# A change to a kernel

A Trainium2 kernel in raw Bass. Each change is traced through the code before it is run; then its result is given, and at the end why.

## The inputs

From the reference program:

~~~python
D_MODEL = 1024
BATCH = 1
SEQ = 512
DEPTH = 2
DEC_BATCH = 8
DEC_SEQ = 8
PAST_LEN = 4096
PAGE_SIZE = 128
N_META = 16
D_MIX = D_MODEL
D_A = D_MIX // 2
D_R = D_MIX - D_A
H_A = 4
DK = D_A // H_A
DV = D_A // H_A
CHUNK = 64
CONV_W = 4
NB_R = 8
BW_R = D_R // NB_R
C_RG = 8.0
D_FF = ((8 * D_MODEL // 3 + 127) // 128) * 128
D_IN = 4 * D_A + 2 * H_A + 2 * D_R
EPS = 1e-6
kernel_name = "hymba_deltanet_rglru_macaron_step"
_drawn_inputs = setup_inputs
def setup_inputs(seed: int = 0) -> dict:
    key = jax.random.key(seed)
    ks = iter(jax.random.split(key, 48))
    f32 = jnp.float32
    def nrm(shape, scale):
        return jax.random.normal(next(ks), shape, f32) * scale
    def gain(shape):
        return 1.0 + nrm(shape, 0.02)
    a_log = jnp.log(jax.random.uniform(next(ks), (DEPTH, H_A), f32, 1.0, 16.0))
    dtv = jnp.exp(jax.random.uniform(next(ks), (DEPTH, H_A), f32, math.log(1e-3), math.log(1e-1)))
    dt_bias = dtv + jnp.log(-jnp.expm1(-dtv))
    a_c = jax.random.uniform(next(ks), (DEPTH, D_R), f32, 0.9, 0.999)
    a_base = a_c ** (1.0 / C_RG)
    lru_lambda = jnp.log(a_base) - jnp.log1p(-a_base)
    return {
        'x_prompt': nrm((BATCH, SEQ, D_MODEL), 1.0),
        'x_sample': nrm((DEC_BATCH, DEC_SEQ, D_MODEL), 1.0),
        'state_delta': nrm((DEPTH, DEC_BATCH, H_A, DK, DV), 0.1),
        'state_delta_conv': nrm((DEPTH, DEC_BATCH, CONV_W - 1, 3 * D_A), 1.0),
        'state_lru': nrm((DEPTH, DEC_BATCH, D_R), 0.5),
        'state_lru_conv': nrm((DEPTH, DEC_BATCH, CONV_W - 1, D_R), 1.0),
        'meta_tokens': nrm((N_META, D_MODEL), 1.0),
        'norm_ffn1': gain((DEPTH, D_MODEL)),
        'w_ffn1_gate': nrm((DEPTH, D_MODEL, D_FF), D_MODEL ** -0.5),
        'w_ffn1_up': nrm((DEPTH, D_MODEL, D_FF), D_MODEL ** -0.5),
        'w_ffn1_down': nrm((DEPTH, D_FF, D_MODEL), D_FF ** -0.5),
        'norm_mix': gain((DEPTH, D_MODEL)),
        'w_in': nrm((DEPTH, D_MODEL, D_IN), D_MODEL ** -0.5),
        'conv_qkv': nrm((DEPTH, CONV_W, 3 * D_A), CONV_W ** -0.5),
        'a_log': a_log,
        'dt_bias': dt_bias,
        'norm_delta_out': gain((DEPTH, DV)),
        'conv_lru_w': nrm((DEPTH, CONV_W, D_R), CONV_W ** -0.5),
        'conv_lru_b': nrm((DEPTH, D_R), 0.01),
        'w_rgate': nrm((DEPTH, NB_R, BW_R, BW_R), BW_R ** -0.5),
        'b_rgate': nrm((DEPTH, D_R), 0.01),
        'w_igate': nrm((DEPTH, NB_R, BW_R, BW_R), BW_R ** -0.5),
        'b_igate': nrm((DEPTH, D_R), 0.01),
        'lru_lambda': lru_lambda,
        'w_out': nrm((DEPTH, D_MIX, D_MODEL), D_MIX ** -0.5),
        'norm_ffn2': gain((DEPTH, D_MODEL)),
        'w_ffn2_gate': nrm((DEPTH, D_MODEL, D_FF), D_MODEL ** -0.5),
        'w_ffn2_up': nrm((DEPTH, D_MODEL, D_FF), D_MODEL ** -0.5),
        'w_ffn2_down': nrm((DEPTH, D_FF, D_MODEL), D_FF ** -0.5),
        'norm_final': gain((D_MODEL,)),
    }
def setup_inputs(seed=0):
    import zlib
    import numpy as np
    out = dict(_drawn_inputs(seed))
    spreads = {}
    factors = {'norm_ffn1': 3.668,
     'norm_delta_out': 20.856,
     'b_rgate': 24.457,
     'b_igate': 8.0,
     'norm_ffn2': 5.239,
     'norm_final': 8.561}
    for name, (base, spread) in spreads.items():
        noise = np.random.default_rng([zlib.crc32(name.encode()), seed]).standard_normal(out[name].shape)
        drawn = base * np.exp(spread * noise) if base else spread * noise
        out[name] = __import__('jax').numpy.asarray(drawn.astype(out[name].dtype))
    for name, factor in factors.items():
        out[name] = (out[name] * factor).astype(out[name].dtype)
    return out
~~~

## The kernel

This version passes the check below. Parts that the changes do not touch are left out, as marked.

~~~python
from contextlib import ExitStack
import numpy as np
import concourse.bass as bass
from concourse import mybir
F32 = mybir.dt.float32
F32R = mybir.dt.float32r
ACT = mybir.ActivationFunctionType
ALU = mybir.AluOpType
P = 128
DEPTH, D, SEQ, N_META = 2, 1024, 512, 16
SEQS, SLEN = 8, 8
TP = N_META + SEQ
TS = SEQS * SLEN
T = TP + TS
HALF = T // 2
KT = D // P
FT = 22
FA, FB = 12, 10
H, DK, DR = 4, 128, 512
TAPS = 4
PAD = TAPS - 1 + TP + SEQS * (TAPS - 1 + SLEN)
CONV = PAD - (TAPS - 1)
SAMP0 = TAPS - 1 + TP
STRIDE = TAPS - 1 + SLEN
SEGS = SEQS
CH = [TS, P, P, P, P, TP - 4 * P]
T0 = [TP, 0, P, 2 * P, 3 * P, 4 * P]
NCH = len(CH)
LEVELS = [[2, 4]] + [[2, 4, 8, 16, 32, 64]] * 4 + [[2, 4, 8]]
SUM_G = (NCH - 1) * H + SEGS * H
EPS = 1e-6
V_NM, V_N2, V_NN, V_CQ, V_CL, V_CB, V_BR, V_BI, V_LAM, V_ALOG, V_DT, V_ON = (
    0, 8, 16, 24, 72, 88, 92, 96, 100, 104, 108, 112)
NV = 113
M_TRI, M_TRIS, M_GT, M_GTS, M_L1T, M_L2, M_L4, M_L8, M_L16, M_L32, M_L64, M_ID, M_ONE = range(13)
N_MASKS, IND = 13, slice(96, 104)
LEVEL_MASK = {2: M_L2, 4: M_L4, 8: M_L8, 16: M_L16, 32: M_L32, 64: M_L64}
U_FFN = 2 * FT + 16
U_MIX = 24
U_OUT = 8
U_LAYER = 2 * U_FFN + U_MIX + U_OUT
B_FFN = (0, U_FFN + U_MIX + U_OUT)
B_MIX = U_FFN
B_OUT = U_FFN + U_MIX
AB_LAYER, AB_FFN, AB_MIX, AB_OUT = 54, (0, 35), 19, 31
CD_LAYER, CD_FFN = 22, (0, 11)
NORMS = 3
SS = KT + 1
SMALL = 5
LRU_A, LRU_D = 5, 11
T_ABS, T_G, T_SS, TOK_D = 3, 21, 22, 26
SP_N = NCH * H + 4
ATANH = [1.0 / (2 * i + 1) for i in range(8, 0, -1)]
def chunk_masks():
    m = np.zeros((N_MASKS, P, P), np.float32)
    r = np.arange(P)
    row, col = r[:, None], r[None, :]
    seg = r // SLEN
    same = seg[:, None] == seg[None, :]
    m[M_TRI] = row <= col
    m[M_TRIS] = (row <= col) & same
    m[M_GT] = row > col
    m[M_GTS] = (row > col) & same
    for s, at in LEVEL_MASK.items():
        m[at] = (row // (2 * s) == col // (2 * s)) & (row % (2 * s) >= s) & (col % (2 * s) < s)
    m[M_L1T] = (row // 2 == col // 2) & (col % 2 == 1) & (row % 2 == 0)
    m[M_ID] = row == col
    m[M_ONE] = 1.0
    m[M_GTS, :, IND] = seg[:, None] == np.arange(SEGS)[None, :]
    return np.ascontiguousarray(m.transpose(1, 0, 2))
def build(nc, I, O):
    ctx = ExitStack()
    def sb(name, shape, dt=F32, stack=ctx):
        return stack.enter_context(nc.sbuf_tensor(name, shape, dt))
    def sem(name):
        return ctx.enter_context(nc.semaphore(name))
    with ctx:
        x = sb("x", [P, KT, T])
        with ExitStack() as st:
            h_hi, h_lo = sb("h_hi", [P, KT, T], F32R, st), sb("h_lo", [P, KT, T], F32R, st)
        with ExitStack() as st:
            y1, attn1, kdec1, vn1, r_s, v_new, o_s, qs = (
                sb(n, [P, H, P], F32, st) for n in ("y1", "attn1", "kdec1", "vn1", "r_s", "v_new", "o_s", "qs"))
            p_c, z_c = (sb(n, [P, H * P // 2], F32, st) for n in ("p_c", "z_c"))
            s0a, s0b = (sb(n, [P, 2, SEQS, P], F32, st) for n in ("s0a", "s0b"))
            s_p = sb("s_p", [P, H, P], F32, st)
        sb("h_room", [P, 2 * KT * T])
        w_raw = sb("w_raw", [P, 2, FA * P])
        w_hi, w_lo = sb("w_hi", [P, 2, FA * P], F32R), sb("w_lo", [P, 2, FA * P], F32R)
        rms, rstd = sb("rms", [P, T]), sb("rstd", [P, T])
        gain0 = sb("gain0", [P, KT])
        vec = sb("vec", [P, NV])
        w_ba = sb("w_ba", [P, KT * 8])
        w_ba_hi, w_ba_lo = sb("w_ba_hi", [P, KT * 8], F32R), sb("w_ba_lo", [P, KT * 8], F32R)
        w_ri = sb("w_ri", [P, 4, 2, P])
        conv_hist = sb("conv_hist", [P, 16, SEQS, TAPS - 1])
        lru_h0 = sb("lru_h0", [P, 4, SEQS])
        conv_new = sb("conv_new", [P, 16, 27])
        lru_new = sb("lru_new", [P, 4, 9])
        mask = sb("mask", [P, N_MASKS, P])
        ones_r = sb("ones_r", [P, P], F32R)
        tok = {n: sb("tok_" + n, [P, NCH, H]) for n in
               ("beta", "g", "nk", "nb", "bk2", "rq", "rq2", "nq", "rk")}
        logit = sb("logit", [P, NCH, 8])
        g_hi, g_lo = sb("g_hi", [P, NCH, H], F32R), sb("g_lo", [P, NCH, H])
        kq_ss = sb("kq_ss", [P, NCH, 8])
        ea = sb("ea", [P, H])
        lam8 = sb("lam8", [P, 8])
        h_start = sb("h_start", [P, SEQS])
        e_g, e_gs, e_gt = sb("e_g", [P, 32]), sb("e_gs", [P, 8]), sb("e_gt", [P, 8])
        g_seg = sb("g_seg", [P, SEGS, H])
        e_last = sb("e_last", [P, SUM_G])
        o_ss, o_ms, o_rms, o_rec, o_fac = (sb(n, [P, H]) for n in ("o_ss", "o_ms", "o_rms", "o_rec", "o_fac"))
        eps = sb("eps", [P, 2])
        with ExitStack() as st:
            mid_hi, mid_lo = (sb(n, [P, FA, T], F32R, st) for n in ("mid_hi", "mid_lo"))
            gate_s, silu_s, prod = (sb(n, [P, 2, T], F32, st) for n in ("gate_s", "silu_s", "prod"))
            up_s = sb("up_s", [P, T], F32, st)
            sq = sb("sq", [P, 2, T], F32, st)
            ss = sb("ss", [P, T], F32, st)
            ss_hi, ss_lo = sb("ss_hi", [P, T], F32R, st), sb("ss_lo", [P, T], F32R, st)
        with ExitStack() as st:
            cp = sb("cp", [P, 2, PAD], F32, st)
            acc = sb("acc", [P, PAD], F32, st)
            with ExitStack() as inner:
                sq_k = sb("sq_k", [P, 4, T], F32, inner)
            em, attn0, nt, z_m, y0 = (sb(n, [P, H, P], F32, st) for n in ("em", "attn0", "nt", "z_m", "y0"))
            sp = {n: sb("sp_" + n, [P, SP_N], F32, st) for n in ("y", "abs", "e", "z", "z2", "p", "out")}
            sb("gap0", [P, KT * T - 3 * PAD - 5 * H * P - 7 * SP_N], F32, st)
            lt = sb("lt", [P, 4, T], F32, st)
            with ExitStack() as inner:
                sq_q = sb("sq_q", [P, 4, T], F32, inner)
            kdec0, vn0 = (sb(n, [P, H, P], F32, st) for n in ("kdec0", "vn0"))
            after_r = sb("after_r", [P, 2, P], F32R, st)
            gr_hi, gr_lo = (sb(n, [P, H, P], F32R, st) for n in ("gr_hi", "gr_lo"))
            sb("gap1", [P, 4 * T - 4 * H * P - 2 * P], F32, st)
            z_s = sb("z_s", [P, 4, T], F32, st)
            x_c = sb("x_c", [P, 3, T], F32, st)
            sb("gap2", [P, T], F32, st)
            kqv = sb("kqv", [P, 12, T], F32, st)
            y_s = sb("y_s", [P, 4, T], F32, st)
        y_c, attn, kdec, vn_s = (y0, y1), (attn0, attn1), (kdec0, kdec1), (vn0, vn1)
        vseg = cp[:, :, :].rearrange("p a t -> p (a t)")[:, 0:SEGS * P].rearrange("p (s d) -> p s d", s=SEGS)
        ks_t = acc[:, 0:4 * TS].rearrange("p (b k t) -> p b k t", b=2, k=2)
        pair = [ctx.enter_context(nc.psum_tensor(f"pair{n}", [P, 2, 512], F32)) for n in "ABCD"]
        PA0, PA1, PB0, PB1, PC0, PC1, PD0, PD1 = (pair[i // 2][:, i % 2, :] for i in range(8))
        w_loaded = [sem("w_loaded0"), sem("w_loaded1")]
        w_hi_done, w_lo_done, unit_done = (sem(n) for n in (
            "w_hi_done", "w_lo_done", "unit_done"))
        silu_done, prod_done, mid_hi_done, mid_done = (sem(n) for n in (
            "silu_done", "prod_done", "mid_hi_done", "mid_done"))
        h_hi_done, h_done, sq_done, ss_step, ss_hi_done, ss_lo_done, ss_done = (sem(n) for n in (
            "h_hi_done", "h_done", "sq_done", "ss_step", "ss_hi_done", "ss_lo_done", "ss_done"))
        rms_done, rstd_done, init_done = (sem(n) for n in (
            "rms_done", "rstd_done", "init_done"))
        x_loaded = [sem(f"x_loaded{k}") for k in range(KT)]
        gain_loaded, mask_loaded, small_loaded, s0a_loaded, s0b_loaded = (sem(n) for n in (
            "gain_loaded", "mask_loaded", "small_loaded", "s0a_loaded", "s0b_loaded"))
        states_out, seqs_out, y_out, y_stored = (sem(n) for n in (
            "states_out", "seqs_out", "y_out", "y_stored"))
        pad_done, conv_step, conv_done, kqv_done = (sem(n) for n in (
            "pad_done", "conv_step", "conv_done", "kqv_done"))
        wba_hi_done, wba_done, lg_done, lg_scaled, logit_done, kq_sq_done, kq_sum_done = (sem(n) for n in (
            "wba_hi_done", "wba_done", "lg_done", "lg_scaled", "logit_done", "kq_sq_done", "kq_sum_done"))
        tok_d, tok_a, gsum_done, gexp_done = (sem(n) for n in (
            "tok_d", "tok_a", "gsum_done", "gexp_done"))
        gelu_done, ri_done, lru_a, lru_d, silu_z_done = (sem(n) for n in (
            "gelu_done", "ri_done", "lru_a", "lru_d", "silu_z_done"))
        grhs_done, dt_done, em_done, emm_done, kq_done = (sem(n) for n in (
            "grhs_done", "dt_done", "em_done", "emm_done", "kq_done"))
        kt_done, vt_done, kdec_done, vscaled_done, nt_done, attn_done = (sem(n) for n in (
            "kt_done", "vt_done", "kdec_done", "vscaled_done", "nt_done", "attn_done"))
        y0_tmp, y0_done, z0_done, z_init, nz_done, p_done, zp_done, z_upd, zt_done, y_upd = (sem(n) for n in (
            "y0_tmp", "y0_done", "z0_done", "z_init", "nz_done", "p_done", "zp_done", "z_upd", "zt_done", "y_upd"))
        ks_done, qs_done, qs_scaled, r_done, zr_done, vnew_done, av_done, kv_done, s_done = (sem(n) for n in (
            "ks_done", "qs_done", "qs_scaled", "r_done", "zr_done", "vnew_done", "av_done", "kv_done", "s_done"))
        o_done, o_sq_done, o_step, o_rms_done, on_done, ot_done, og_done = (sem(n) for n in (
            "o_done", "o_sq_done", "o_step", "o_rms_done", "on_done", "ot_done", "og_done"))
        seg_done, kst_done, kstt_done, vseg_done, segkv_done, seg_s_done = (sem(n) for n in (
            "seg_done", "kst_done", "kstt_done", "vseg_done", "segkv_done", "seg_s_done"))
        oy_hi_done, oy_done = (sem(n) for n in (
            "oy_hi_done", "oy_done"))
        taken = [sem("taken" + n) for n in "ABCD"]
        block = ctx.enter_context(nc.Block())
        def lv(c, k):
            return sum(len(LEVELS[i]) for i in range(c)) + k
        LV = lv(NCH, 0)
        def at(l, c, k, g):
            return l * (2 * LV) + (2 * lv(c, k) + g + 1)
        def bc(ap, n):
            return ap.unsqueeze(2).to_broadcast([ap.shape[0], ap.shape[1], n])
        def bh(ap, n):
            return ap.unsqueeze(1).to_broadcast([ap.shape[0], n, ap.shape[1]])
        def cols(pr):
            return pair[pr][:, :, 0:HALF]
        def tiles(ap):
            return ap.rearrange("p (a t) -> p a t", a=2)
        def seq(ap, n=SEQS):
            return ap.rearrange("p (b t) -> p b t", b=n)
        def samples(buf, first, n):
            return seq(buf[:, SAMP0:PAD])[:, :, first:first + n]
        def xc(c):
            return x_c[:, c % 3, :]
        def head(t, n, m):
            return t[0:n, :, 0:m]
        def bank(b, n, m):
            return b[0:n, 0:H * m].rearrange("p (h m) -> p h m", h=H)
        def lower(ap, s):
            return ap.rearrange("p h (b t) -> p h b t", t=2 * s)[:, :, :, 0:s]
        def packed(b, n, s):
            return b[0:n, 0:H * n // 2].rearrange("p (h b t) -> p h b t", h=H, t=s)
        def tok_e(c, n, after):
            if c == 0:
                return e_gs[0:n, after * H:(after + 1) * H]
            if c == NCH - 1:
                return e_gt[0:n, after * H:(after + 1) * H]
            return e_g[0:n, after * 16 + (c - 1) * H:after * 16 + c * H]
        def seg_state(h, s):
            return (s0a if h < 2 else s0b)[:, h % 2, s, :]
        def turned(c):
            return PB0 if c == NCH - 1 else PA1
        PARTS = ((P, slice(1, 5)), (CH[0], slice(0, 1)), (CH[5], slice(5, 6)))
        @block.sync
        def _(eng):
            for k in range(KT):
                eng.dma_start(x[:, k, :], I["xT"][k]).then_inc(x_loaded[k], 16)
            eng.sem_inc(w_lo_done, 2)
            def load(u, pairs, src, at, n):
                with eng.Fori(0, pairs) as it:
                    for s in range(2):
                        eng.wait_ge(w_lo_done, u + it * 2 + (s + 1))
                        eng.dma_start(w_raw[:, s, 0:n], src[at + it * 2 + s]).then_inc(w_loaded[s], 16)
            def ffn(l, f):
                u = l * U_LAYER + B_FFN[f]
                load(u, FA, I["wgu"], l * (4 * FT) + f * 2 * FT, KT * P)
                load(u + 2 * FA, KT // 2, I["wda"], l * (2 * KT) + f * KT, FA * P)
                load(u + (2 * FA + KT), FB, I["wgu"], l * (4 * FT) + (f * 2 * FT + 2 * FA), KT * P)
                load(u + (2 * FT + KT), KT // 2, I["wdb"], l * (2 * KT) + f * KT, FB * P)
            with eng.Fori(0, DEPTH) as l:
                ffn(l, 0)
                load(l * U_LAYER + B_MIX, U_MIX // 2, I["win"], l * U_MIX, KT * P)
                load(l * U_LAYER + B_OUT, U_OUT // 2, I["wout"], l * U_OUT, KT * P)
                ffn(l, 1)
            for k in range(KT):
                eng.wait_ge(y_out, k + 1)
                eng.dma_start(O["y"][k], x[:, k, :]).then_inc(y_stored, 16)
            eng.wait_ge(y_stored, 16 * KT)
            eng.wait_ge(states_out, DEPTH * 16 * 2)
            eng.wait_ge(seqs_out, DEPTH * 16 * 3)
        @block.gpsimd
        def _(eng):
            count = eng.alloc_register("awaited_count")
            def apart(sem, value):
                eng.reg_mov(count, value)
                eng.wait_ge(mask_loaded, 16)
                eng.wait_ge(sem, count)
            eng.dma_start(gain0[:, :], I["gain0"]).then_inc(gain_loaded, 16)
            eng.dma_start(mask[:, :, :], I["mask"]).then_inc(mask_loaded, 16)
            with eng.Fori(0, DEPTH) as l:
                eng.wait_ge(rstd_done, l * NORMS + 1)
                for dst, name in ((vec[:, :], "vec"), (w_ba[:, :], "wba"), (w_ri[:, :, :, :], "wri"),
                                  (conv_hist[:, :, :, :], "chist"), (lru_h0[:, :, :], "lru0")):
                    eng.dma_start(dst, I[name][l]).then_inc(small_loaded, 16)
                u = l * U_LAYER + B_MIX
                with eng.Fori(0, U_MIX // 2) as it:
                    for s in range(2):
                        eng.wait_ge(w_hi_done, u + it * 2 + (s + 1))
                        eng.tensor_tensor(w_lo[:, s, 0:KT * P], w_raw[:, s, 0:KT * P],
                                          w_hi[:, s, 0:KT * P].bitcast(F32), ALU.subtract).then_inc(w_lo_done, 1)
                apart(kq_sum_done, l + 1)
                eng.tensor_copy(after_r[:, 0, :], mask[:, M_GT, :])
                eng.tensor_copy(after_r[:, 1, :], mask[:, M_GTS, :])
                eng.wait_ge(tok_d, l * TOK_D + T_G)
                def spread(c):
                    n = CH[c]
                    if c:
                        eng.wait_ge(dt_done, l * NCH + c)
                    tri = bh(mask[0:n, M_TRIS if c == 0 else M_TRI, 0:n], H)
                    eng.tensor_tensor(head(gr_hi, n, n), tri, bc(g_hi[0:n, c, :].bitcast(F32), n), ALU.mult)
                    eng.tensor_tensor(head(gr_lo, n, n), tri, bc(g_lo[0:n, c, :], n), ALU.mult).then_inc(grhs_done, 1)
                spread(0)
                apart(unit_done, u + (U_MIX + 2))
                eng.dma_start(s0a[:, :, :, :], I["s0"][l * 2]).then_inc(s0a_loaded, 16)
                eng.dma_start(s0b[:, :, :, :], I["s0"][l * 2 + 1]).then_inc(s0b_loaded, 16)
                spread(1)
                apart(lru_d, l * (4 * LRU_D) + 4 * LRU_D + 1)
                eng.dma_start(O["conv"][l], conv_new[:, :, :]).then_inc(states_out, 16)
                eng.dma_start(O["lru"][l], lru_new[:, :, :]).then_inc(states_out, 16)
                spread(2)
                apart(seg_s_done, l * H + H)
                eng.dma_start(O["ds"][l * 2], s0a[:, :, :, :]).then_inc(seqs_out, 16)
                eng.dma_start(O["ds"][l * 2 + 1], s0b[:, :, :, :]).then_inc(seqs_out, 16)
                for c in range(3, NCH):
                    spread(c)
                apart(s_done, l * NCH + NCH)
                eng.dma_start(O["dp"][l], s_p[:, :, :]).then_inc(seqs_out, 16)
        @block.scalar
        def _(eng):
            eng.sem_inc(unit_done, 2)
            eng.sem_inc(ss_step, 2)
            eng.sem_inc(kqv_done, 1)
            def split(u, s, n):
                eng.wait_ge(w_loaded[s], u * 8 + (16 - 8 * s))
                eng.wait_ge(unit_done, u + 1)
                eng.activation(w_hi[:, s, 0:n], w_raw[:, s, 0:n], ACT.Copy).then_inc(w_hi_done, 1)
            def new_x(m, s, gain, norm):
                eng.wait_ge(ss_step, norm * SS + m + 2)
                eng.activation(sq[:, s, :], x[:, m, :], ACT.Square).then_inc(sq_done, 1)
                eng.activation(h_hi[:, m, :], x[:, m, :], ACT.Copy, scale=gain).then_inc(h_hi_done, 1)
            def root(norm):
                eng.wait_ge(ss_step, norm * SS + (SS + 2))
                eng.activation(ss_hi[:, :], ss[:, :], ACT.Copy).then_inc(ss_hi_done, 1)
                eng.wait_ge(ss_done, norm + 1)
                eng.activation(tiles(rms[:, :]), cols(3), ACT.Sqrt, bias=eps[:, 0:1], scale=1.0 / D).then_inc(rms_done, 1)
            def gate_up(u, ab, tg, n, prev):
                def gate(use, s):
                    eng.wait_ge(taken[s], use + 2)
                    eng.activation(silu_s[:, s, :], gate_s[:, s, :], ACT.Silu).then_inc(silu_done, 1)
                def up(t, k, s):
                    eng.wait_ge(prod_done, t + 1)
                    eng.activation(mid_hi[:, k, :], prod[:, s, :], ACT.Copy).then_inc(mid_hi_done, 1)
                def turn(it, first):
                    v = u + it * 4
                    split(v, 0, KT * P)
                    prev(0) if first else gate(ab + it - 1, 1)
                    split(v + 1, 1, KT * P)
                    prev(1) if first else up(tg + it * 2 - 1, it * 2 - 1, 1)
                    split(v + 2, 0, KT * P)
                    gate(ab + it, 0)
                    split(v + 3, 1, KT * P)
                    up(tg + it * 2, it * 2, 0)
                turn(0, True)
                with eng.Fori(1, n // 2) as it:
                    turn(it, False)
                return lambda i: up(tg + (n - 1), n - 1, 1) if i else gate(ab + (n // 2 - 1), 1)
            def to_x(u, ab, n, norm, gain_col, prev, split_first=True):
                def evac(it, s):
                    if norm is not None:
                        m = it * 2 + s
                        eng.wait_ge(taken[s], ab + it + 2)
                        new_x(m, s, vec[:, bass.ds(gain_col + m, 1)], norm)
                def turn(it, first):
                    for s in range(2):
                        if split_first or s or not first:
                            split(u + it * 2 + s, s, n)
                        prev(s) if first else evac(it - 1, s)
                turn(0, True)
                with eng.Fori(1, KT // 2) as it:
                    turn(it, False)
                return lambda s: evac(KT // 2 - 1, s)
            def ffn(l, f, prev):
                u, ab, tg = l * U_LAYER + B_FFN[f], l * AB_LAYER + AB_FFN[f], l * (2 * FT) + f * FT
                t = gate_up(u, ab, tg, FA, prev)
                t = to_x(u + 2 * FA, ab + FA // 2, FA * P, None, 0, t)
                t = gate_up(u + (2 * FA + KT), ab + (FA // 2 + 4), tg + FA, FB, t)
                eng.wait_ge(small_loaded, l * (16 * SMALL) + 16 * SMALL)
                return to_x(u + (2 * FT + KT), ab + (FT // 2 + 4), FB * P, l * NORMS + (1 + 2 * f), (V_NM, V_NN)[f], t)
            def mix(l, prev):
                u, ab = l * U_LAYER + B_MIX, l * AB_LAYER + AB_MIX
                la, ld = l * (4 * LRU_A), l * (4 * LRU_D)
                def evac_kqv(j):
                    eng.wait_ge(conv_done, l * 16 + j + 1)
                    eng.activation(kqv[:, j, 0:TP], acc[:, 0:TP], ACT.Silu)
                    eng.activation(seq(kqv[:, j, TP:T]),
                                   samples(acc, 0, SLEN), ACT.Silu).then_inc(kqv_done, 1)
                def evac_gate(c):
                    eng.wait_ge(taken[1], ab + (6 + c + 1) + 1)
                    eng.activation(y_s[:, c, :], y_s[:, c, :], ACT.Gelu_apprx_tanh).then_inc(gelu_done, 1)
                def evac_z(c):
                    eng.wait_ge(taken[c % 2], ab + (10 + c // 2 + 1) + 1)
                    eng.activation(z_s[:, c, :], z_s[:, c, :], ACT.Silu).then_inc(silu_z_done, 1)
                def w_ba_high():
                    eng.activation(w_ba_hi[:, :], w_ba[:, :], ACT.Copy).then_inc(wba_hi_done, 1)
                def squares():
                    eng.wait_ge(kqv_done, l * 12 + 13)
                    for j in range(8):
                        eng.activation((sq_k if j < 4 else sq_q)[:, j % 4, :], kqv[:, 4 + j, :], ACT.Square).then_inc(kq_sq_done, 1)
                def tok1():
                    n = l * TOK_D
                    eng.wait_ge(tok_d, n + T_ABS)
                    eng.activation(sp["e"][:, :], sp["abs"][:, :], ACT.Exp, scale=-1.0)
                    eng.activation(ea[:, :], vec[:, V_ALOG:V_ALOG + H], ACT.Exp)
                    eng.activation(tok["beta"][:, :, :], logit[:, :, 0:4], ACT.Sigmoid).then_inc(tok_a, 1)
                def tok2():
                    eng.wait_ge(gsum_done, l + 1)
                    eng.activation(e_g[:, :], PD0[:, 0:32], ACT.Exp)
                    eng.activation(e_gs[0:CH[0], :], PD0[0:CH[0], 32:40], ACT.Exp)
                    eng.activation(e_gt[0:CH[5], :], PD0[0:CH[5], 40:48], ACT.Exp)
                    eng.activation(e_last[:, :], PD0[:, 48:48 + SUM_G], ACT.Exp).then_inc(gexp_done, 1)
                    eng.wait_ge(tok_d, l * TOK_D + T_SS)
                    eng.activation(tok["nk"][:, :, :], kq_ss[:, :, 0:4], ACT.Sqrt, bias=eps[:, 0:1])
                    eng.activation(tok["nq"][:, :, :], kq_ss[:, :, 4:8], ACT.Sqrt, bias=eps[:, 1:2], scale=float(DK)).then_inc(tok_a, 1)
                def lru_gates(c):
                    eng.wait_ge(ri_done, l * 4 + (c + 1))
                    eng.wait_ge(lru_d, ld + c * LRU_D + 1)
                    eng.activation(tiles(lt[:, 1, :]), cols(2), ACT.Sigmoid, bias=vec[:, V_BR + c:V_BR + c + 1]).then_inc(lru_a, 1)
                    eng.activation(tiles(lt[:, 2, :]), cols(3), ACT.Sigmoid, bias=vec[:, V_BI + c:V_BI + c + 1]).then_inc(lru_a, 1)
                def lru_decay(c):
                    eng.wait_ge(lru_a, la + (c * LRU_A + 1))
                    eng.activation(lt[:, 3, :], lt[:, 1, :], ACT.Tanh, scale=lam8[:, c:c + 1]).then_inc(lru_a, 1)
                    eng.activation(lt[:, 1, :], lt[:, 1, :], ACT.Exp, scale=lam8[:, 4 + c:5 + c]).then_inc(lru_a, 1)
                def lru_2(c):
                    eng.wait_ge(lru_d, ld + (c * LRU_D + 3) + 1)
                    eng.activation(lt[:, 0, :], lt[:, 3, :], ACT.Sqrt).then_inc(lru_a, 1)
                def turn(it, first):
                    for s in range(2):
                        split(u + it * 2 + s, s, KT * P)
                        prev(s) if first else evac_kqv(it * 2 - 3 + s)
# ... lines 409 to 468 left out
            def split_o(l):
                eng.wait_ge(og_done, l * NCH + NCH)
                for j in range(4):
                    eng.activation(mid_hi[:, j, :], kqv[:, 8 + j, :], ACT.Copy).then_inc(oy_hi_done, 1)
                eng.wait_ge(seqs_out, l * 48 + 48)
            def decays(l, c):
                n = CH[c]
                eng.wait_ge(dt_done, l * NCH + c + 1)
                eng.activation(head(em, n, n), bank(PB1, n, n), ACT.Exp).then_inc(em_done, 1)
            def first_z(l, c):
                n = CH[c]
                eng.wait_ge(z0_done, l * NCH + c + 1)
                eng.activation(packed(z_c, n, LEVELS[c][0]), lower(bank(PC0, n, n), LEVELS[c][0]), ACT.Copy)
                eng.activation(head(z_m, n, n), bank(PC0, n, n), ACT.Copy).then_inc(z_init, 1)
            def new_y(l, c, k):
                n = CH[c]
                for g in range(2):
                    hs = slice(2 * g, 2 * g + 2)
                    eng.wait_ge(zt_done, at(l, c, k, g))
                    eng.activation(y_c[c % 2][0:n, hs, 0:n], bank((PD0, PD1)[g], n, n)[:, hs], ACT.Copy).then_inc(y_upd, 1)
# ... lines 489 to 502 left out
            def o_squares(l, c):
                n = CH[c]
                eng.wait_ge(o_done, l * NCH + c + 1)
                for h in range(H):
                    ins = eng.activation(qs[0:n, h, :], o_s[0:n, h, :], ACT.Square, accum_out=o_ss[0:n, h:h + 1])
                ins.then_inc(o_sq_done, 1)
            def o_root(l, c):
                n = CH[c]
                eng.wait_ge(o_step, l * (3 * NCH) + (3 * c + 1))
                eng.activation(o_rms[0:n, :], o_ms[0:n, :], ACT.Sqrt, bias=eps[0:n, 0:1]).then_inc(o_rms_done, 1)
            eng.wait_ge(gain_loaded, 16)
            eng.wait_ge(init_done, 1)
            for k in range(KT):
                eng.wait_ge(x_loaded[k], 16)
                new_x(k, k % 2, gain0[:, k:k + 1], 0)
            with eng.Fori(0, DEPTH) as l:
# ... lines 519 to 522 left out
                def behind_out(s, last=t):
                    last(s)
                    if s:
                        root(l * NORMS + 2)
                        eng.wait_ge(states_out, l * (16 * 2) + 16 * 2)
# ... lines 528 to 532 left out
        def _(eng):
            def split(u, s, n):
                eng.wait_ge(w_hi_done, u + 1)
                eng.tensor_tensor(w_lo[:, s, 0:n], w_raw[:, s, 0:n], w_hi[:, s, 0:n].bitcast(F32), ALU.subtract).then_inc(w_lo_done, 1)
            def h_low(m, gain, nh):
                eng.wait_ge(h_hi_done, nh + 1)
                eng.scalar_tensor_tensor(h_lo[:, m, :], x[:, m, :], gain, h_hi[:, m, :].bitcast(F32), ALU.mult, ALU.subtract).then_inc(h_done, 1)
            def new_x(m, s, gain, norm):
                eng.wait_ge(sq_done, norm * KT + m + 1)
                eng.wait_ge(ss_step, norm * SS + m + 3)
                eng.tensor_tensor(ss[:, :], ss[:, :], sq[:, s, :], ALU.add).then_inc(ss_step, 1)
                h_low(m, gain, norm * KT + m)
            def root(norm):
                eng.wait_ge(ss_hi_done, norm + 1)
                eng.tensor_tensor(ss_lo[:, :], ss[:, :], ss_hi[:, :].bitcast(F32), ALU.subtract).then_inc(ss_lo_done, 1)
                eng.wait_ge(rms_done, norm + 1)
                eng.reciprocal(rstd[:, :], rms[:, :]).then_inc(rstd_done, 1)
                eng.wait_ge(rstd_done, norm + 1)
            def gate_up(u, ab, cd, tg, n, prev):
                def gate(v, s):
                    eng.wait_ge(unit_done, v + 3)
                    eng.tensor_tensor(tiles(gate_s[:, s, :]), cols(s), tiles(rstd[:, :]), ALU.mult).then_inc(taken[s], 1)
# ... lines 555 to 577 left out
                def evac(it, s):
                    m = it * 2 + s
                    eng.wait_ge(unit_done, u + m + 3)
                    eng.scalar_tensor_tensor(tiles(x[:, m, :]), cols(s), weight, tiles(x[:, m, :]), ALU.mult, ALU.add).then_inc(taken[s], 1)
                    if norm is not None:
                        eng.wait_ge(taken[s], ab + it + 2)
                        new_x(m, s, vec[:, bass.ds(gain_col + m, 1)], norm)
                def turn(it, first):
                    for s in range(2):
                        if split_first or s or not first:
                            split(u + it * 2 + s, s, n)
                        prev(s) if first else evac(it - 1, s)
# ... lines 590 to 595 left out
            def ffn(l, f, prev):
                u, ab, cd, tg = l * U_LAYER + B_FFN[f], l * AB_LAYER + AB_FFN[f], l * CD_LAYER + CD_FFN[f], l * (2 * FT) + f * FT
                t = gate_up(u, ab, cd, tg, FA, prev)
                t = to_x(u + 2 * FA, ab + FA // 2, FA * P, 0.5, None, 0, t)
                t = gate_up(u + (2 * FA + KT), ab + (FA // 2 + 4), cd + FA // 2, tg + FA, FB, t)
                eng.wait_ge(taken[1], ab + (FA // 2 + 4) + 1)
                eng.wait_ge(small_loaded, l * (16 * SMALL) + 16 * SMALL)
                return to_x(u + (2 * FT + KT), ab + (FT // 2 + 4), FB * P, 0.5, l * NORMS + (1 + 2 * f), (V_NM, V_NN)[f], t)
# ... lines 604 to 636 left out
                def scaled(s, m, dst):
                    eng.wait_ge(unit_done, u + m + 3)
                    eng.tensor_tensor(tiles(dst), cols(s), tiles(rstd[:, :]), ALU.mult).then_inc(taken[s], 1)
                count = [0]
                def step(ins):
                    count[0] += 1
                    ins.then_inc(tok_d, 1)
                    eng.wait_ge(tok_d, l * TOK_D + count[0])
# ... lines 645 to 693 left out
                def lru_1(c):
                    n = [ld + c * LRU_D]
                    eng.wait_ge(lru_a, la + (c * LRU_A + 4))
                    eng.tensor_tensor(lt[:, 2, :], lt[:, 2, :], xc(c), ALU.mult).then_inc(lru_d, 1)
                    eng.tensor_tensor(lt[:, 0, :], lt[:, 1, :], lt[:, 1, :], ALU.mult).then_inc(lru_d, 1)
                    eng.wait_ge(lru_d, n[0] + 3)
                    eng.scalar_tensor_tensor(lt[:, 3, :], lt[:, 0, :], 1.0, lt[:, 3, :], ALU.add, ALU.mult).then_inc(lru_d, 1)
# ... lines 701 to 789 left out
            def split_o(l):
                for j in range(4):
                    eng.wait_ge(oy_hi_done, l * KT + (j + 5))
                    eng.tensor_tensor(mid_lo[:, j, :], kqv[:, 8 + j, :], mid_hi[:, j, :].bitcast(F32), ALU.subtract).then_inc(oy_done, 1)
                eng.wait_ge(oy_done, l * KT + KT)
                eng.wait_ge(seqs_out, l * 48 + 48)
            def tk(name, c):
                return tok[name][0:CH[c], c, :]
            def decays(l, c):
                n, lc = CH[c], l * NCH + c
                tri = bh(mask[0:n, M_TRIS if c == 0 else M_TRI, 0:n], H)
                eng.wait_ge(em_done, lc + 1)
                eng.tensor_tensor(head(em, n, n), head(em, n, n), tri, ALU.mult).then_inc(emm_done, 1)
# ... lines 803 to 810 left out
                eng.wait_ge(nt_done, lc + 1)
                eng.tensor_tensor(head(y, n, n), head(nt, n, n), bh(mask[0:n, M_L1T, 0:n], H), ALU.mult).then_inc(y0_tmp, 1)
                eng.wait_ge(y0_tmp, lc + 1)
                eng.tensor_tensor(head(y, n, n), bh(mask[0:n, M_ID, 0:n], H), head(y, n, n), ALU.subtract).then_inc(y0_done, 1)
            def masked(l, c):
                n, lc = CH[c], l * NCH + c
                eng.tensor_tensor(head(attn[c % 2], n, n), bank(PC1, n, n), head(em, n, n), ALU.mult).then_inc(attn_done, 1)
                eng.wait_ge(kt_done, lc + 1)
                eng.tensor_tensor(kdec[c % 2][0:n, :, :], bank(PD1, n, P), bc(tok_e(c, n, 1), P), ALU.mult).then_inc(kdec_done, 1)
            def scale_v(l, c):
                n, lc = CH[c], l * NCH + c
                eng.wait_ge(vt_done, lc + 1)
                eng.tensor_tensor(vn_s[c % 2][0:n, :, :], bank(PD0, n, P), bc(tk("nk", c), P), ALU.mult).then_inc(vscaled_done, 1)
            def level(l, c, k):
                if c == NCH or k >= len(LEVELS[c]):
                    return
                n, s = CH[c], LEVELS[c][k]
                m = mask[0:n, LEVEL_MASK[s], 0:n].rearrange("p (b t) -> p b t", t=2 * s)[:, :, 0:s]
                for g in range(2):
                    hs = slice(2 * g, 2 * g + 2)
                    eng.wait_ge(nz_done, at(l, c, k, g))
                    eng.tensor_tensor(packed(p_c, n, s)[:, hs], packed((PC0, PC1)[g], n, s)[:, hs],
                                      m.unsqueeze(1).to_broadcast([n, 2, n // (2 * s), s]), ALU.mult).then_inc(p_done, 1)
                for g in range(2):
                    hs = slice(2 * g, 2 * g + 2)
                    if k == 0:
                        eng.wait_ge(z_init, l * NCH + c + 1)
                    else:
                        eng.wait_ge(z_upd, at(l, c, k - 1, g))
                    eng.wait_ge(zp_done, at(l, c, k, g))
                    z = lower(head(z_m, n, n), s)[:, hs]
                    eng.tensor_tensor(z, z, packed((PC0, PC1)[g], n, s)[:, hs], ALU.subtract).then_inc(z_upd, 1)
            def residual(l, c):
                n, lc = CH[c], l * NCH + c
                if c == 0:
                    eng.wait_ge(kstt_done, l * H + H)
                else:
                    eng.wait_ge(ks_done, l * (NCH - 1) + c)
                eng.wait_ge(vscaled_done, lc + 1)
                for h in range(H):
                    ins = eng.scalar_tensor_tensor(r_s[0:n, h, :], PA0[0:n, h * P:(h + 1) * P], tok_e(c, n, 0)[:, h:h + 1],
                                                   vn_s[c % 2][0:n, h, :], ALU.mult, ALU.subtract)
                ins.then_inc(r_done, 1)
            def new_v(l, c):
                n, lc = CH[c], l * NCH + c
                eng.wait_ge(zr_done, lc + 1)
                eng.tensor_tensor(v_new[0:n, :, :], bank(PB0, n, P), bc(tk("nb", c), P), ALU.mult).then_inc(vnew_done, 1)
            def update(l, c):
                n, lc = CH[c], l * NCH + c
                if c:
                    eng.wait_ge(kv_done, l * (NCH - 1) + c)
                    for h in range(H):
                        at = (c - 1) * H + h
                        ins = eng.scalar_tensor_tensor(s_p[:, h, :], s_p[:, h, :], e_last[:, at:at + 1],
                                                       PB1[:, h * P:(h + 1) * P], ALU.mult, ALU.add)
                    ins.then_inc(s_done, 1)
                    eng.wait_ge(s_done, l * NCH + (c + 1))
                eng.wait_ge(av_done, lc + 1)
                eng.wait_ge(qs_scaled, lc + 1)
                eng.tensor_tensor(o_s[0:n, :, :], qs[0:n, :, :], bank(PA0, n, P), ALU.add).then_inc(o_done, 1)
                if c == 0:
                    eng.wait_ge(vnew_done, lc + 1)
                    segments(l, 0)
            def o_mean(l, c):
                n = CH[c]
                eng.wait_ge(o_sq_done, l * NCH + c + 1)
                eng.scalar_tensor_tensor(o_ms[0:n, :], o_ss[0:n, :], 1.0 / DK, tk("rq2", c), ALU.mult, ALU.mult).then_inc(o_step, 1)
                if c == 0:
                    segments(l, 1)
            def o_norm(l, c):
                n, lc, st = CH[c], l * NCH + c, l * (3 * NCH) + 3 * c
                eng.wait_ge(o_rms_done, lc + 1)
                eng.reciprocal(o_rec[0:n, :], o_rms[0:n, :]).then_inc(o_step, 1)
                eng.wait_ge(o_step, st + 2)
                eng.tensor_tensor(o_fac[0:n, :], o_rec[0:n, :], tk("rq", c), ALU.mult).then_inc(o_step, 1)
                eng.wait_ge(o_step, st + 3)
                eng.tensor_tensor(o_s[0:n, :, :], o_s[0:n, :, :], bc(o_fac[0:n, :], P), ALU.mult).then_inc(on_done, 1)
                if c == 0:
                    segments(l, 2)
            def o_gate(l, c):
                n, t0 = CH[c], T0[c]
                eng.wait_ge(ot_done, l * NCH + c + 1)
                eng.scalar_tensor_tensor(kqv[:, 8:12, t0:t0 + n], bank(turned(c), P, n), vec[:, V_ON:V_ON + 1],
                                         z_s[:, :, t0:t0 + n], ALU.mult, ALU.mult).then_inc(og_done, 1)
                if c == 0:
                    segments(l, 3)
            def segments(l, h):
                n = CH[0]
                def spread_v(h):
                    eng.tensor_tensor(vseg[0:n, :, :], bh(v_new[0:n, h, :], SEGS), bc(mask[0:n, M_GTS, IND], P), ALU.mult).then_inc(vseg_done, 1)
                if h == 0:
                    spread_v(0)
                eng.wait_ge(segkv_done, l * H + (h + 1))
                if h < H - 1:
                    spread_v(h + 1)
                for s in range(SEGS):
                    at = (NCH - 1) * H + s * H + h
                    ins = eng.scalar_tensor_tensor(seg_state(h, s), seg_state(h, s), e_last[:, at:at + 1],
                                                   (PB0, PB1)[s // 4][:, (s % 4) * P:(s % 4 + 1) * P], ALU.mult, ALU.add)
                ins.then_inc(seg_s_done, 1)
            for t in taken:
                eng.sem_inc(t, 1)
            eng.sem_inc(lru_d, 1)
            eng.memset(eps[:, 0:1], EPS)
            eng.memset(eps[:, 1:2], EPS * DK)
            eng.memset(logit[:, :, :], 0.0)
            eng.memset(kq_ss[:, :, :], 0.0).then_inc(init_done, 1)
            eng.wait_ge(mask_loaded, 16)
            eng.tensor_copy(ones_r[:, :], mask[:, M_ONE, :]).then_inc(init_done, 1)
            eng.memset(ss[:, :], 0.0).then_inc(ss_step, 1)
            eng.wait_ge(gain_loaded, 16)
            for k in range(KT):
                eng.wait_ge(x_loaded[k], 16)
                new_x(k, k % 2, gain0[:, k:k + 1], 0)
            with eng.Fori(0, DEPTH) as l:
                t = ffn(l, 0, lambda s: root(l * NORMS) if s else None)
                mix(l, t)
                t = to_x(l * U_LAYER + B_OUT, l * AB_LAYER + AB_OUT, KT * P, 1.0, l * NORMS + 2, V_N2,
                         lambda s: None if s else split_o(l), split_first=False)
                def behind_out(s, last=t):
                    last(s)
                    if s:
                        root(l * NORMS + 2)
                        eng.wait_ge(states_out, l * (16 * 2) + 16 * 2)
                t = ffn(l, 1, behind_out)
                t(0)
                t(1)
            root(DEPTH * NORMS)
            for k in range(KT):
                eng.scalar_tensor_tensor(x[:, k, :], x[:, k, :], vec[:, V_NN + k:V_NN + k + 1], rstd[:, :], ALU.mult, ALU.mult).then_inc(y_out, 1)
        @block.tensor
        def _(eng):
            def product(pr, s, nk, hi, lo, u, each=None, tiles_at=None):
                eng.wait_ge(w_lo_done, u + 3)
                for k in range(nk):
                    if each:
                        each(k)
                    at = tiles_at[k] if tiles_at else k
                    w = slice(k * P, (k + 1) * P)
                    for a, b in ((w_hi, hi), (w_hi, lo), (w_lo, hi)):
                        for half in range(2):
                            ins = eng.matmul(pair[pr][:, half, 0:HALF], a[:, s, w], b[:, at, half * HALF:(half + 1) * HALF],
                                             start=k == 0 and b is hi and a is w_hi, stop=k == nk - 1 and a is w_lo)
                ins.then_inc(unit_done, 1)
            def sum_squares(norm):
                eng.wait_ge(ss_lo_done, norm + 1)
                for part in (ss_hi, ss_lo):
                    for half in range(2):
                        ins = eng.matmul(pair[3][:, half, 0:HALF], ones_r[:, :], part[:, half * HALF:(half + 1) * HALF],
                                         start=part is ss_hi, stop=part is ss_lo)
                ins.then_inc(ss_done, 1)
            def gate_up(u, ab, cd, n, norm=None, behind=None):
                def turn(it, first):
                    v = u + it * 4
                    for s in range(2):
                        eng.wait_ge(taken[s], ab + it + 1)
                        product(s, 0, KT, h_hi, h_lo, v + 2 * s, (lambda k: eng.wait_ge(h_done, norm * KT + (k + 1))) if first and s == 0 and norm is not None else None)
                        if first and s == 0 and behind:
                            behind()
                        if first and s == 1 and norm is not None:
                            eng.wait_ge(rms_done, norm + 1)
                        eng.wait_ge(taken[2 + s], cd + it + 1)
                        product(2 + s, 1, KT, h_hi, h_lo, v + 2 * s + 1)
                turn(0, True)
                with eng.Fori(1, n // 2) as it:
                    turn(it, False)
            def to_x(u, ab, nk, wait0, tiles_at=None):
                def turn(it, first):
                    for s in range(2):
                        eng.wait_ge(taken[s], ab + it + 1)
                        product(s, s, nk, mid_hi, mid_lo, u + it * 2 + s, wait0 if first and s == 0 else None, tiles_at)
                turn(0, True)
                with eng.Fori(1, KT // 2) as it:
                    turn(it, False)
            def ffn(l, f, norm, behind=None):
                u, ab, cd, tg = l * U_LAYER + B_FFN[f], l * AB_LAYER + AB_FFN[f], l * CD_LAYER + CD_FFN[f], l * (2 * FT) + f * FT
                gate_up(u, ab, cd, FA, norm, behind)
                to_x(u + 2 * FA, ab + FA // 2, FA, lambda k: eng.wait_ge(mid_done, tg + (k + 1)))
                gate_up(u + (2 * FA + KT), ab + (FA // 2 + 4), cd + FA // 2, FB)
                to_x(u + (2 * FT + KT), ab + (FT // 2 + 4), FB, lambda k: eng.wait_ge(mid_done, tg + (FA + k + 1)))
            def mix(l):
                u, ab = l * U_LAYER + B_MIX, l * AB_LAYER + AB_MIX
                norm = l * NORMS + 1
                eng.wait_ge(taken[0], ab + 1)
                product(0, 0, KT, h_hi, h_lo, u, lambda k: eng.wait_ge(h_done, norm * KT + (k + 1)))
                sum_squares(norm)
                eng.wait_ge(taken[1], ab + 1)
                product(1, 1, KT, h_hi, h_lo, u + 1)
                with eng.Fori(1, 6) as it:
                    for s in range(2):
                        eng.wait_ge(taken[s], ab + it + 1)
                        product(s, s, KT, h_hi, h_lo, u + it * 2 + s)
                def logits():
                    eng.wait_ge(wba_done, l + 1)
                    for k in range(KT):
                        for a, b in ((w_ba_hi, h_hi), (w_ba_hi, h_lo), (w_ba_lo, h_hi)):
                            for half in range(2):
                                ins = eng.matmul(pair[2][0:8, half, 0:HALF], a[:, k * 8:k * 8 + 8], b[:, k, half * HALF:(half + 1) * HALF],
                                                 start=k == 0 and a is w_ba_hi and b is h_hi, stop=k == KT - 1 and a is w_ba_lo)
                    ins.then_inc(lg_done, 1)
                def turn_logits():
                    eng.wait_ge(lg_scaled, l + 1)
                    for c in range(NCH):
                        n, t0 = CH[c], T0[c]
                        ins = eng.matmul(PC0[0:n, c * 8:c * 8 + 8], z_s[0:8, 0, t0:t0 + n], mask[0:8, M_ID, 0:8], start=True, stop=True)
                    ins.then_inc(logit_done, 1)
                def kq_sums():
                    for j in range(8):
                        eng.wait_ge(kq_sq_done, l * 8 + (j + 1))
                        for c in range(NCH):
                            n, t0 = CH[c], T0[c]
                            ins = eng.matmul(PC1[0:n, c * 8 + j:c * 8 + j + 1], (sq_k if j < 4 else sq_q)[:, j % 4, t0:t0 + n],
                                             mask[:, M_ONE, 0:1], start=True, stop=True)
                    ins.then_inc(kq_sum_done, 1)
                def g_sums():
                    g, ns, nr = tok["g"], CH[0], CH[5]
                    eng.wait_ge(tok_d, l * TOK_D + T_G)
                    g4 = g[:, 1:5, :].rearrange("p c h -> p (c h)")
                    mm = lambda out, a, b: eng.matmul(out, a, b, start=True, stop=True)
                    mm(PD0[:, 0:16], mask[:, M_TRI, :], g4)
# ... lines 1031 to 1034 left out
                    mm(PD0[0:nr, 44:48], mask[0:nr, M_GT, 0:nr], g[0:nr, 5, :])
                    mm(PD0[:, 48:64], mask[:, M_ONE, :], g4)
                    mm(PD0[:, 64:68], mask[0:nr, M_ONE, :], g[0:nr, 5, :])
                    mm(PD0[:, 68:68 + SEGS * H], mask[0:ns, M_ONE, :], g_seg[0:ns, :, :].rearrange("p s h -> p (s h)")).then_inc(gsum_done, 1)
                def ri(c):
                    eng.wait_ge(conv_done, l * 16 + (12 + c + 1))
# ... lines 1041 to 1090 left out
            def wait(c, sem, value):
                if CH[c] < P:
                    eng.reg_mov(count, value)
                    eng.wait_ge(init_done, 2)
                    value = count
                eng.wait_ge(sem, value)
            def mm(out, a, b):
                return eng.matmul(out, a, b, start=True, stop=True)
# ... lines 1099 to 1184 left out
                def turn_head(h):
                    wait(c, kst_done, l * H + (h + 1))
                    eng.transpose(PA0[0:n, h * P:(h + 1) * P], ks_t[:, h % 2, 0, :], mask[:, M_ID, :])
                    eng.transpose(PA1[0:n, h * P:(h + 1) * P], ks_t[:, h % 2, 1, :], mask[:, M_ID, :]).then_inc(kstt_done, 1)
# ... lines 1189 to 1197 left out
            def z_r(l, c):
                n = CH[c]
                wait(c, r_done, l * NCH + c + 1)
                wait(c, y_upd, l * (2 * LV) + 2 * lv(c + 1, 0))
                for h in range(H):
                    ins = mm(PB0[0:n, h * P:(h + 1) * P], y_c[c % 2][0:n, h, 0:n], r_s[0:n, h, :])
                ins.then_inc(zr_done, 1)
# ... lines 1205 to 1216 left out
            def segments(l, h):
                i, n = l * H + (h + 1), CH[0]
                wait(0, vseg_done, i)
                if h:
                    wait(0, seg_s_done, i - 1)
                mm(PB0[:, :], kdec[0][0:n, h, :], vseg[0:n, 0:4, :])
                mm(PB1[:, :], kdec[0][0:n, h, :], vseg[0:n, 4:8, :]).then_inc(segkv_done, 1)
            def o_turned(l, c):
                n = CH[c]
                wait(c, on_done, l * NCH + c + 1)
                for h in range(H):
                    ins = eng.transpose(turned(c)[:, h * n:(h + 1) * n], o_s[0:n, h, :], mask[0:n, M_ID, 0:n])
                ins.then_inc(ot_done, 1)
                if c == 0:
                    segments(l, 3)
            eng.wait_ge(init_done, 2)
            with eng.Fori(0, DEPTH) as l:
                ffn(l, 0, l * NORMS, lambda: sum_squares(l * NORMS))
# ... lines 1235 to 1239 left out
_OUTS = {"y": (KT, P, T), "conv": (DEPTH, P, 16, 27), "lru": (DEPTH, P, 4, 9), "dp": (DEPTH, P, H, P), "ds": (DEPTH * 2, P, 2, SEQS, P)}
def _units(w, m_tiles):
    rows = w.shape[0]
    return w.reshape(rows // P, P, m_tiles, P).transpose(2, 1, 0, 3).reshape(m_tiles, P, rows)
def _per_tile(v):
    return np.moveaxis(v.reshape(v.shape[:-1] + (-1, P)), -1, 0).reshape(P, -1)
def _rows(v):
    return np.broadcast_to(v, (P, v.shape[0]))
# ... lines 1248 to 1256 left out
        after = n1[l + 1] if l + 1 < DEPTH else a["norm_final"]
# ... lines 1258 to 1300 left out
def kernel(**inputs):
# ... lines 1302 to 1305 left out
    I = {n[3:]: nc.dram_tensor(n, v.shape, mybir.dt.from_np(v.dtype), kind="ExternalInput").ap() for n, v in arrays.items()}
    O = {n: nc.dram_tensor(f"out_{n}", s, F32, kind="ExternalOutput").ap() for n, s in _OUTS.items()}
# ... lines 1308 to 1311 left out
~~~

## The check

Each version is built for the chip and then run in the instruction-level simulator with its race detector on. The run must end, and the outputs must be finite and agree with the reference within bounds. A version can fail by a data race, a semaphore race, a deadlock, NaN or inf, wrong values, a read of memory that it has not written, or a refusal by the build. The simulator fills memory that was never written with NaN and refuses most reads of bytes that still belong to an earlier tile.

## Change 1, to the kernel above

~~~diff
--- before.py
+++ after.py
@@ -255,6 +255,7 @@
                 eng.wait_ge(mask_loaded, 16)
                 eng.wait_ge(sem, count)
             eng.dma_start(gain0[:, :], I["gain0"]).then_inc(gain_loaded, 16)
+            eng.wait_ge(x_loaded[KT - 1], 16)
             eng.dma_start(mask[:, :, :], I["mask"]).then_inc(mask_loaded, 16)
             with eng.Fori(0, DEPTH) as l:
                 eng.wait_ge(rstd_done, l * NORMS + 1)
@@ -915,13 +916,14 @@
             eng.memset(eps[:, 1:2], EPS * DK)
             eng.memset(logit[:, :, :], 0.0)
             eng.memset(kq_ss[:, :, :], 0.0).then_inc(init_done, 1)
-            eng.wait_ge(mask_loaded, 16)
-            eng.tensor_copy(ones_r[:, :], mask[:, M_ONE, :]).then_inc(init_done, 1)
+            eng.memset(ones_r[:, :], 1.0).then_inc(init_done, 1)
             eng.memset(ss[:, :], 0.0).then_inc(ss_step, 1)
             eng.wait_ge(gain_loaded, 16)
             for k in range(KT):
                 eng.wait_ge(x_loaded[k], 16)
                 new_x(k, k % 2, gain0[:, k:k + 1], 0)
+            eng.wait_ge(mask_loaded, 16)
+            eng.wait_ge(init_done, 2)
             with eng.Fori(0, DEPTH) as l:
                 t = ffn(l, 0, lambda s: root(l * NORMS) if s else None)
                 mix(l, t)
~~~

### Trace

1. Hunks in order.
   - Pool queue: `eng.wait_ge(x_loaded[KT - 1], 16)` now stands between the `gain0` and `mask` DMAs, touching `x_loaded[7]` and the start of the `mask` load.
   - Vector setup: the wait on `mask_loaded` and the copy `mask[:, M_ONE, :]` -> `ones_r` go; `memset(ones_r, 1.0)` takes over the second `init_done` increment.
   - Vector, after the `new_x` loop: `wait_ge(mask_loaded, 16)` and `wait_ge(init_done, 2)` are added before `Fori`.

2. Can the Pool wait block for ever? `x_loaded[7]` is raised by 16 by the eighth load in the sync block, `eng.dma_start(x[:, k, :], I["xT"][k]).then_inc(x_loaded[k], 16)`. No wait precedes those eight loads. The semaphore is never cleared and has one producing DMA, so 16 means that transfer has landed. `gain0` is issued before the new wait, so scalar's `wait_ge(gain_loaded, 16)` does not depend on it. The chain is x -> Pool -> mask -> vector, with no edge back.

3. Could vector reach its late wait only after something that itself needs the mask? Before `Fori`, vector does `new_x(0..7)`. Trip 0 needs `sq_done` 1 and `ss_step` 3: scalar adds 2 and the `ss` memset adds 1, giving 3. Scalar's trip 0 waits for `ss_step` 2 and proceeds. Trip 4 has vector waiting for 7, which is 2+1 plus four adds; trip 7 waits for 10, which is 2+1 plus seven. Scalar stays at `m+2`. None of these reads `mask` or waits on `mask_loaded`, so vector arrives at the wait.

4. Waits that left with the removed block: `init_done` 2 used to imply that `mask` had landed, and the tensor engine's `eng.wait_ge(init_done, 2)` leaned on that. Is any tensor read of `mask` now unordered with the DMA? At l=0, `ffn(0, 0, ...)` reads `w_hi`, `h_hi`, `ones_r` and, in `to_x`, `mid_hi`, but no mask plane. Its `gate_up` waits `taken[s]` at `ab+it+1`: trip 0 needs 1, satisfied by the startup `sem_inc(t, 1)`; trip 1 needs 2, which only a vector evacuation inside `Fori` supplies. That evacuation follows `wait_ge(mask_loaded, 16)` on the same queue. FA//2 = 6 trips (last waits 6) come before any mix code.

5. The first printed tensor mask read is in mix, for example `mask[0:8, M_ID, 0:8]` in `turn_logits` or `mask[:, M_ONE, 0:1]` in `kq_sums`. Tensor by then has passed step 4's `taken` waits, so the path mask DMA -> vector wait -> vector increment -> tensor wait covers it. The register form `wait(c, ...)` also uses `init_done` 2, but only later in the same mix. The second layer is later still. This closes on `taken` at trip 1.

6. Other mask readers. Pool's copies into `after_r` and `spread` follow `apart(kq_sum_done, l + 1)`, which contains `eng.wait_ge(mask_loaded, 16)`. Vector's `decays`, `level` and `segments` run inside `Fori`, behind the moved wait. Scalar's printed lines read no mask; its copies and exponentials use other tensors. The omitted lines are not guessed at.

7. `init_done` counts: the `kq_ss` memset brings 1, the `ones_r` memset brings 2, in program order on one engine. Scalar's `wait_ge(init_done, 1)` wants the `eps` memsets, still before increment 1. Tensor's 2 now means `ones_r` is written, exactly what `sum_squares` reads later. Vector's own wait for 2 is already satisfiable by its preceding memset. No second incrementer exists.

8. Is the memset legal and correct? `ones_r` is a 128 x 128 F32R SBUF tensor, four-byte elements, written once by VectorE. 1.0 is exact in any rounded form, and the old source plane is `m[M_ONE] = 1.0`, so values match. The write covers the whole tensor, so no NaN remains. The open point is whether the builder accepts memset with an F32R destination: the Trainium skill does not say; it lists VectorE memset generally and shows no such limit. No other F32R memset is printed.

9. Forecast: no race, deadlock or unwritten read was found. The riskiest new access is the tensor engine's mask read now that `init_done` 2 no longer covers it; vector's `wait_ge(mask_loaded, 16)` before `Fori`, joined to tensor's second-trip `taken` wait, closes it. A build refusal of the F32R memset remains as the residual risk. The version is expected to pass.

Verdict before the run: it passes the check (chance of passing: 70 in 100).

### Result

The version was refused by the build.

~~~text
AssertionError: memset: ap has dtype dt.float32r, which MEMSET cannot write (the compiler back end fails NEFF generation with NCC_IXCG864, an ISA check); memset a float32 bitcast of the access pattern instead, ap.bitcast(dt.float32), which fills it with the constant's float32 bits (a float32r matmul truncates the low 12 mantissa bits of whatever the tile holds)
  line 1310, in kernel: build(nc, I, O)
  line 533, in build: @block.vector
  line 919, in _: eng.memset(ones_r[:, :], 1.0).then_inc(init_done, 1)
~~~

## Trying a fix

Step 8 left this open and step 9 kept it as the residual risk. Line 919, the change's `eng.memset(ones_r[:, :], 1.0)`, gives MEMSET a dt.float32r destination, which the build refuses. A float32 bitcast is needed; 1.0 has zero low mantissa bits, so truncation keeps it.

~~~diff
--- before.py
+++ after.py
@@ -917,5 +917,5 @@
             eng.memset(logit[:, :, :], 0.0)
             eng.memset(kq_ss[:, :, :], 0.0).then_inc(init_done, 1)
-            eng.memset(ones_r[:, :], 1.0).then_inc(init_done, 1)
+            eng.memset(ones_r[:, :].bitcast(F32), 1.0).then_inc(init_done, 1)
             eng.memset(ss[:, :], 0.0).then_inc(ss_step, 1)
             eng.wait_ge(gain_loaded, 16)
~~~

The destination becomes float32, as the message asks, over the same bytes, and `init_done` still reaches 2. The printed memsets of `eps`, `logit`, `kq_ss` and `ss` already have float32 destinations. The remaining risk is a fault that the refusal hid: the matmul might object to a float32 producer for `ones_r`, or the later `mask` load might race in a left-out line. The message's own advice and the `taken` chain make both unlikely. Chance of passing: 88 in 100.

The patched version passed the check.

The run confirms that filling `ones_r` through its F32 view is accepted and gives right values; the patched version was not run on a chip. The patch cures the fault for the check and gives up no part of the change. "A float32 bitcast is needed" holds only while the constant comes from a memset: a converting `tensor_copy` into `ones_r` built before. No other printed memset has an F32R destination. The moved waits were not tested alone.

## Why change 1 failed

The deciding rule comes from the build's message: a memset may not write an F32R destination, though it may fill the same bytes through an F32 view. Before the change, `eng.tensor_copy(ones_r[:, :], mask[:, M_ONE, :])` protected these lines, as a copy from an F32 source may have an F32R output. Construction stops at the memset, so the moved waits never come into play in the failing version.

On a chip. The build refuses this version, so no program exists and nothing reaches a chip.

The trace in hindsight. Step 8 asked the right question, whether the builder accepts a memset with an F32R destination, but found no answer, and step 9 carried it only as "residual risk" and wrongly expected the version to pass. Value and element size were checked; acceptance of the dtype was left unproven and then weighed as likely.

The printed code held a hint: the new operand was the only F32R memset printed, while the other F32R tiles whose writers are printed get their data from `activation`, `tensor_copy`, `tensor_tensor` or `scalar_tensor_tensor`. The hint is not proof, but step 8 noticed the oddity ("No other F32R memset is printed") and did not let it move the verdict far enough.

On recount the deciding numbers of steps 3, 4 and 7 hold: `ss_step` 7 and 10, `taken` 1, 2 and 6, and `init_done` 2. The moved waits were not the fault; they stay in the patched version, which passed.

To carry over. When a change adds a memset, check the dtype of the access pattern that it writes: MEMSET cannot write a `float32r` one, so fill the same bytes through an F32 view, or use an instruction that may write F32R, such as a converting copy.
